# A change to a kernel

A Trainium2 kernel in Tile for eight cores. Each change is traced through the code before it is run; then its result is given, and at the end why.

## The reference

~~~python
import jax, jax.numpy as jnp
from jax import lax
import numpy as np
D_MODEL = 1024
BATCH = 1
SEQ = 1024
DEPTH = 1
MIX_WIDTH = D_MODEL
HGRN_WIDTH = MIX_WIDTH // 2
CONV_WIDTH = MIX_WIDTH - HGRN_WIDTH
HGRN_HEAD_DIM = 128
HGRN_HEADS = HGRN_WIDTH // HGRN_HEAD_DIM
CONV_GROUPS = 4
CONV_GROUP_DIM = CONV_WIDTH // CONV_GROUPS
CONV_TAPS = 3
CHUNK = 64
IN_COLS = 4 * HGRN_WIDTH + 3 * CONV_WIDTH
PEER_HEADS = 8
PEER_NKEYS = 128
PEER_EXPERTS = PEER_NKEYS * PEER_NKEYS
PEER_QDIM = 256
PEER_HALF = PEER_QDIM // 2
PEER_TOPK = 16
TOKEN_BLOCK = 128
EPS = 1e-6
kernel_name = "hymba_hgrn2_shortconv_peer_adaln"
def rmsnorm(x, w):
    xf = x.astype(jnp.float32)
    y = xf * lax.rsqrt(jnp.mean(xf * xf, axis=-1, keepdims=True) + EPS)
    return (y * w.astype(jnp.float32)).astype(x.dtype)
def group_rmsnorm(x, w, groups):
    shp = x.shape
    xg = x.reshape(shp[:-1] + (groups, shp[-1] // groups))
    return rmsnorm(xg, w.reshape(groups, shp[-1] // groups)).reshape(shp)
def hgrn2_chunkwise(q, k, v, log_f):
    B, H, S, DK = q.shape
    DV = v.shape[-1]
    n = S // CHUNK
    def to_chunks(t):
        return t.reshape(B, H, n, CHUNK, t.shape[-1]).transpose(2, 0, 1, 3, 4)
    qc, kc, vc, gc = to_chunks(q), to_chunks(k), to_chunks(v), to_chunks(log_f)
    causal = jnp.tril(jnp.ones((CHUNK, CHUNK), dtype=bool))[:, :, None]
    def step(state, inp):
        qb, kb, vb, gb = inp
        b = jnp.cumsum(gb, axis=2)
        diff = b[:, :, :, None, :] - b[:, :, None, :, :]
        decay = jnp.exp(jnp.where(causal, diff, -jnp.inf))
        scores = jnp.einsum('bhtd,bhsd,bhtsd->bhts', qb, kb, decay)
        o = (jnp.einsum('bhts,bhsv->bhtv', scores, vb)
             + jnp.einsum('bhtd,bhdv->bhtv', qb * jnp.exp(b), state))
        b_last = b[:, :, -1:, :]
        new_state = (jnp.exp(b_last[:, :, 0, :])[..., None] * state
                     + jnp.einsum('bhsd,bhsv->bhdv', kb * jnp.exp(b_last - b), vb))
        return new_state, o
    s0 = jnp.zeros((B, H, DK, DV), jnp.float32)
    _, o = lax.scan(step, s0, (qc, kc, vc, gc))
    return o.transpose(1, 2, 0, 3, 4).reshape(B, H, S, DV)
def hgrn2_group(p, lb, onorm_w):
    B, S, _ = p.shape
    pf = p.astype(jnp.float32)
    q, f_raw, i, g = jnp.split(pf, 4, axis=-1)
    f = lb + (1.0 - lb) * jax.nn.sigmoid(f_raw)
    log_f = jnp.log(f)
    k = (1.0 - lb) * jax.nn.sigmoid(-f_raw)
    def heads(t):
        return t.reshape(B, S, HGRN_HEADS, HGRN_HEAD_DIM).transpose(0, 2, 1, 3)
    o = hgrn2_chunkwise(heads(q), heads(k), heads(i), heads(log_f))
    o = o.transpose(0, 2, 1, 3).reshape(B, S, HGRN_WIDTH)
    o = group_rmsnorm(o, onorm_w, HGRN_HEADS) * jax.nn.silu(g)
    return o.astype(p.dtype)
def short_conv_group(p, conv_w, onorm_w):
    b_gate, c_gate, xin = jnp.split(p, 3, axis=-1)
    u = c_gate * xin
    y = lax.conv_general_dilated(
        u, conv_w[:, None, :].astype(u.dtype), window_strides=(1,),
        padding=[(CONV_TAPS - 1, 0)], dimension_numbers=('NWC', 'WIO', 'NWC'),
        feature_group_count=CONV_WIDTH)
    y = b_gate * y
    return group_rmsnorm(y, onorm_w, CONV_GROUPS)
def peer(h, w_query, sub_keys, expert_u, expert_v):
    B, S, D = h.shape
    hb = h.reshape(B * S // TOKEN_BLOCK, TOKEN_BLOCK, D)
    def block(xb):
        T = xb.shape[0]
        q = (xb @ w_query).reshape(T, PEER_HEADS, 2, PEER_HALF)
        s = jnp.einsum('thpk,hpnk->thpn', q, sub_keys).astype(jnp.float32)
        top_s, top_i = lax.top_k(s, PEER_TOPK)
        cand_s = top_s[:, :, 0, :, None] + top_s[:, :, 1, None, :]
        cand_i = top_i[:, :, 0, :, None] * PEER_NKEYS + top_i[:, :, 1, None, :]
        best_s, best_pos = lax.top_k(cand_s.reshape(T, PEER_HEADS, PEER_TOPK * PEER_TOPK), PEER_TOPK)
        idx = jnp.take_along_axis(cand_i.reshape(T, PEER_HEADS, PEER_TOPK * PEER_TOPK), best_pos, axis=-1)
        gate = jax.nn.softmax(best_s, axis=-1)
        u = expert_u[idx]
        v = expert_v[idx]
        act = jax.nn.gelu(jnp.einsum('td,thkd->thk', xb, u).astype(jnp.float32), approximate=False)
        return jnp.einsum('thk,thkd->td', (gate * act).astype(xb.dtype), v)
    return lax.map(block, hb).reshape(B, S, D)
def setup_float32(seed: int = 0) -> dict:
    key = jax.random.key(0)
    ks = jax.random.split(key, 17)
    f32 = jnp.float32
    D = D_MODEL
    return {
        "x": jax.random.normal(ks[0], (BATCH, SEQ, D), f32),
        "c": jax.random.normal(ks[1], (BATCH, D), f32),
        "w_ada": jax.random.normal(ks[2], (DEPTH, D, 6 * D), f32) * (0.5 * D ** -0.5),
        "b_ada": jax.random.normal(ks[3], (DEPTH, 6 * D), f32) * 0.02,
        "norm1_w": 1.0 + 0.02 * jax.random.normal(ks[4], (DEPTH, D), f32),
        "w_in": jax.random.normal(ks[5], (DEPTH, D, IN_COLS), f32) * D ** -0.5,
        "hgrn_lb_logits": jax.random.normal(ks[6], (DEPTH + 1, HGRN_WIDTH), f32) * 0.5,
        "hgrn_onorm_w": 1.0 + 0.02 * jax.random.normal(ks[7], (DEPTH, HGRN_WIDTH), f32),
        "conv_w": jax.random.normal(ks[8], (DEPTH, CONV_TAPS, CONV_WIDTH), f32) * CONV_TAPS ** -0.5,
        "conv_onorm_w": 1.0 + 0.02 * jax.random.normal(ks[9], (DEPTH, CONV_WIDTH), f32),
        "w_out": jax.random.normal(ks[10], (DEPTH, MIX_WIDTH, D), f32) * MIX_WIDTH ** -0.5,
        "norm2_w": 1.0 + 0.02 * jax.random.normal(ks[11], (DEPTH, D), f32),
        "peer_w_query": jax.random.normal(ks[12], (DEPTH, D, PEER_HEADS * PEER_QDIM), f32) * D ** -0.5,
        "peer_sub_keys": jax.random.normal(ks[13], (DEPTH, PEER_HEADS, 2, PEER_NKEYS, PEER_HALF), f32) * PEER_HALF ** -0.5,
        "peer_u": jax.random.normal(ks[14], (DEPTH, PEER_EXPERTS, D), f32) * D ** -0.5,
        "peer_v": jax.random.normal(ks[15], (DEPTH, PEER_EXPERTS, D), f32),
        "final_norm_w": 1.0 + 0.02 * jax.random.normal(ks[16], (D,), f32),
    }
def reference_float32(x, c, w_ada, b_ada, norm1_w, w_in, hgrn_lb_logits, hgrn_onorm_w, conv_w,
              conv_onorm_w, w_out, norm2_w, peer_w_query, peer_sub_keys, peer_u, peer_v,
              final_norm_w):
    lower_bounds = jnp.cumsum(jax.nn.softmax(hgrn_lb_logits.astype(jnp.float32), axis=0), axis=0)
    c_act = jax.nn.silu(c)
    for l in range(DEPTH):
        mod = (c_act @ w_ada[l] + b_ada[l])[:, None, :]
        shift1, scale1, gate1, shift2, scale2, gate2 = jnp.split(mod, 6, axis=-1)
        h = rmsnorm(x, norm1_w[l]) * (1.0 + scale1) + shift1
        proj = h @ w_in[l]
        y_a = hgrn2_group(proj[..., :4 * HGRN_WIDTH], lower_bounds[l], hgrn_onorm_w[l])
        y_b = short_conv_group(proj[..., 4 * HGRN_WIDTH:], conv_w[l], conv_onorm_w[l])
        mix = jnp.concatenate([y_a, y_b], axis=-1) @ w_out[l]
        x = x + gate1 * mix
        h = rmsnorm(x, norm2_w[l]) * (1.0 + scale2) + shift2
        x = x + gate2 * peer(h, peer_w_query[l], peer_sub_keys[l], peer_u[l], peer_v[l])
    return rmsnorm(x, final_norm_w)
_drawn_inputs = setup_float32
def setup_float32(seed=0):
    import zlib
    import numpy as np
    out = dict(_drawn_inputs(seed))
    spreads = {}
    factors = {'norm1_w': 3.2,
     'hgrn_onorm_w': 51.003,
     'conv_onorm_w': 117.301,
     'final_norm_w': 26.598,
     'norm2_w': 22.288}
    for name, (base, spread) in spreads.items():
        noise = np.random.default_rng([zlib.crc32(name.encode()), seed]).standard_normal(out[name].shape)
        drawn = base * np.exp(spread * noise) if base else spread * noise
        out[name] = __import__('jax').numpy.asarray(drawn.astype(out[name].dtype))
    for name, factor in factors.items():
        out[name] = (out[name] * factor).astype(out[name].dtype)
    return out
def setup_inputs():
    return {k: jnp.asarray(v).astype(jnp.bfloat16) for k, v in setup_float32(0).items()}
def reference(**inputs):
    out = reference_float32(**{k: v.astype(jnp.float32) for k, v in inputs.items()})
    return jax.tree.map(lambda v: v.astype(jnp.bfloat16), out)
~~~

## The kernel

This version passes the check below. Parts that the changes do not touch are left out, as marked.

~~~python
from contextlib import ExitStack
from concourse import mybir, bass
BF = mybir.dt.bfloat16
F32 = mybir.dt.float32
I32 = mybir.dt.int32
U16 = mybir.dt.uint16
ALU = mybir.AluOpType
ACT = mybir.ActivationFunctionType
AX = mybir.AxisListType
RG = [list(range(8))]
EPS = 1e-6
def input_shard_spec():
    ab = ("core_a", "core_b")
    abh = ("core_a", "core_b", "hbm")
    return {
        "hgrn_lb_logits": (None, ab),
        "hgrn_onorm_w": (None, ab),
        "conv_w": (None, None, ab),
        "conv_onorm_w": (None, ab),
        "peer_w_query": (None, None, abh),
        "peer_sub_keys": (None, abh, None, None, None),
        "peer_u": (None, abh, None),
        "peer_v": (None, abh, None),
    }
def after(tc, later, earlier, sync=False):
    cls = mybir.DependencyClass.Sync if sync else mybir.DependencyClass.NoSync
    tc.add_manual_dep(later.ins, earlier.ins.name, mybir.DependencyInfo(cls, mybir.DependencyReason.DATA), reason="order")
def exchange(tc, out, in_, pattern, rearrange=False):
    with tc.collective(replica_groups=RG, shared_outs=[out], sems=1) as cc:
        (sem,) = cc.sems
        kw = {"rearrange": pattern} if rearrange else {"repeat": pattern}
        inc = cc.remote_dma_broadcast_einops(out, in_, remote_sem=sem, **kw)
        cc.wait_inc(sem, inc, acquire=[out])
AG = "R p f -> S p R f"
A2A = "R p S f -> S p R f"
def kernel(tc, ins, outs):
    nc = tc.nc
    V, S, G, T = nc.vector, nc.scalar, nc.gpsimd, nc.tensor
    pid = nc.partition_id()
    head = pid // 2
    half = pid % 2
    slot = pid * half
    def act(out, in_, f, **kw):
        return S.activation(out, in_, f, **kw)
    P = tc.sbuf_pool(name="persist", bufs=1)
    PS = tc.psum_pool(name="ps", bufs=1)
    with P as per, PS as psp, ExitStack() as regions:
        EN = mybir.EngineType
        regions.enter_context(tc.manual_schedule(engines={EN.PE, EN.DVE, EN.Activation}))
        def bank(dt=F32, shape=(128, 512), tag="A", bufs=5):
            return psp.tile(list(shape), dt, name="bk" + tag, tag=tag, bufs=bufs)
        def tbank(shape, dt):
            return psp.tile(list(shape), dt, name="tb", tag="T", bufs=3)
        identf = per.tile([128, 128], F32, name="identf")
        ident = per.tile([128, 128], BF, name="ident")
        ones = per.tile([128, 128], BF, name="ones")
        onesf = per.tile([128, 128], F32, name="onesf")
        iota0 = per.tile([128, 128], BF, name="iota0")
        iota1 = per.tile([128, 128], BF, name="iota1")
        iotai = per.tile([128, 4, 128], I32, name="iotai")
# ... lines 61 to 63 left out
        G.affine_select(out=identf[:], in_=onesf[:], pattern=[[-1, 128]], compare_op=ALU.is_equal,
                        fill=0.0, base=0, channel_multiplier=1)
        G.affine_select(out=ident[:], in_=ones[:], pattern=[[-1, 128]], compare_op=ALU.is_equal,
                        fill=0.0, base=0, channel_multiplier=1)
# ... lines 68 to 70 left out
        epst = per.tile([128, 2], F32, name="epst")
        V.memset(epst[:, 0:1], 1024 * EPS)
        V.memset(epst[:, 1:2], 128 * EPS)
        def rsqrt(out, in_, col):
            act(out, in_, ACT.Ln, bias=epst[:, col:col + 1])
            act(out, out, ACT.Exp, scale=-0.5)
        UT = [per.tile([128, 8, 128], BF, name=f"UT{e}", tag=f"uv{e}") for e in range(16)]
        wq = per.tile([128, 8, 256], BF, name="wq")
        keysT = per.tile([128, 2, 128], BF, name="keysT")
        vT1 = per.tile([128, 10], F32, name="vT1")
        vT = per.tile([128, 33], F32, name="vT")
        modA = per.tile([128, 8, 2], F32, name="modA")
        modB = per.tile([128, 8, 4], F32, name="modB")
        a2 = per.tile([128, 8], F32, name="a2")
        g2bc = per.tile([128, 1024], F32, name="g2bc")
        fwg = per.tile([128, 256], F32, name="fwg")
        blk = per.tile([128, 128], F32, name="blk")
        x1T = per.tile([128, 8, 128], F32, name="x1T")
        h2T = per.tile([128, 2, 8, 64], BF, name="h2T")
        with tc.sbuf_pool(name="front", bufs=1) as fr:
            vec1 = fr.tile([10, 128], BF, name="vec1")
            vecs = fr.tile([33, 128], BF, name="vecs")
            wadaA = fr.tile([128, 8, 256], BF, name="wadaA")
            wadaB = fr.tile([128, 8, 512], BF, name="wadaB", tag="wb")
            xh = fr.tile([128, 4, 1024], BF, name="xh", tag="xh")
            win = fr.tile([128, 8, 7, 128], BF, name="win")
            xo = fr.tile([128, 1024], BF, name="xo")
            keys = fr.tile([128, 2, 128], BF, name="keys")
            wout = fr.tile([128, 8, 1024], BF, name="wout")
            r128 = lambda ap: ap.rearrange("o (r c) -> (o r) c", c=128)
            wa = ins["w_ada"][0].rearrange("(k p) n -> p k n", p=128)
            S.dma_start(out=vec1[0:8, :], in_=r128(ins["c"][:, :]))
            S.dma_start(out=vec1[8:10, :], in_=r128(ins["b_ada"][:, bass.ds(pid * 256, 256)]))
            for q in range(2):
                nc.sync.dma_start(out=wadaA[:, 4 * q:4 * q + 4, :], in_=wa[:, 4 * q:4 * q + 4, bass.ds(pid * 256, 256)])
            for t in range(4):
                nc.sync.dma_start(out=xh[:, t, :], in_=ins["x"][0, bass.ds(half * 512 + t * 128, 128), :])
            vecB = fr.tile([4, 128], BF, name="vecB")
            for lo_, n_, src in ((0, 8, r128(ins["norm1_w"][:, :])), (8, 8, r128(ins["norm2_w"][:, :])),
                                 (16, 2, ins["hgrn_lb_logits"][:, :]), (18, 1, ins["hgrn_onorm_w"][:, :]),
                                 (19, 3, ins["conv_w"][0]), (22, 1, ins["conv_onorm_w"][:, :]),
                                 (23, 8, ins["final_norm_w"][:].rearrange("(r c) -> r c", c=128))):
                nc.sync.dma_start(out=vecs[lo_:lo_ + n_, :], in_=src)
            nc.sync.dma_start(out=vecB[:], in_=r128(ins["b_ada"][:, bass.ds(2048 + pid * 512, 512)]))
            queue = []
            def paced(out, in_, depth):
                d = nc.sync.dma_start(out=out, in_=in_)
                if len(queue) >= depth:
                    after(tc, d, queue[-depth], sync=True)
                queue.append(d)
                return d
            def late_loads(gate):
                for b in (1, 2, 0, 5, 6, 4, 3):
                    src = ins["w_in"][0, :, bass.ds(head * 128 + 512 * b, 128)]
                    d = nc.sync.dma_start(out=win[:, :, b, :], in_=src.rearrange("(k p) c -> p k c", p=128))
                    after(tc, d, gate, sync=True)
                    queue.append(d)
                for q in range(4):
                    paced(wadaB[:, 2 * q:2 * q + 2, :], wa[:, 2 * q:2 * q + 2, bass.ds(2048 + pid * 512, 512)], 4)
                wo = ins["w_out"][0].rearrange("(k p) d -> p k d", p=128)
                for q in range(8):
                    paced(wout[:, q, :], wo[:, q, :], 4)
            def last_loads(gate):
                for s in range(2):
                    d = paced(xo[64 * s:64 * s + 64, :], ins["x"][0, bass.ds(pid * 64 + 512 * s, 64), :], 3)
                    after(tc, d, gate, sync=True)
                ustage = []
                for e in range(16):
                    u = fr.tile([128, 1024], BF, name="ust", tag="ust", bufs=5)
                    paced(u[:], ins["peer_u"][0, e * 128:(e + 1) * 128, :], 3)
                    ustage.append(u)
                    if e == 7:
                        paced(wq[:], ins["peer_w_query"][0].rearrange("(k p) n -> p k n", p=128), 3)
                        paced(keys[:], ins["peer_sub_keys"][0, 0].rearrange("z n k -> n z k"), 3)
                return ustage
            tv1 = tbank([128, 10], BF)
            T.transpose(tv1[:], vec1[:], ident[0:10, 0:10])
            V.tensor_copy(vT1[:], tv1[:])
            cact = fr.tile([128, 8], BF, name="cact")
            ce = fr.tile([128, 8], F32, name="ce")
# ... lines 151 to 154 left out
            def modulation(w, cols, bias, out):
                mp = bank(shape=(128, cols), tag="T", bufs=3)
                for n in range(cols):
                    for k in range(8):
                        T.matmul(mp[:, n:n + 1], lhsT=w[:, k, n * 128:(n + 1) * 128], rhs=cact[:, k:k + 1],
                                 start=(k == 0), stop=(k == 7))
                mine = fr.tile([128, cols], F32, name=f"mine{cols}")
                gate = V.tensor_add(mine[:], mp[:], bias)
                exchange(tc, out, mine[:], AG)
                return gate
            ss = fr.tile([128, 4], F32, name="ss")
            rs = fr.tile([128, 4], F32, name="rs")
            junk = fr.tile([128, 1024], BF, name="junk")
            junk2 = fr.tile([128, 1024], BF, name="junk2")
            hi = fr.tile([128, 4, 128], BF, name="hi")
            lo = fr.tile([128, 4, 128], BF, name="lo")
            dg = fr.tile([128, 4, 128], F32, name="dg")
            def sumsq(t):
                if t % 2 == 0:
                    act(junk[:], xh[:, t, :], ACT.Square, accum_out=ss[:, t:t + 1])
                else:
                    V.scalar_tensor_tensor(junk2[:], xh[:, t, :], 1.0, xh[:, t, :], op0=ALU.mult, op1=ALU.mult, accum_out=ss[:, t:t + 1])
            def scales(t):
                rsqrt(rs[:, t:t + 1], ss[:, t:t + 1], 0)
                V.tensor_scalar(dg[:, t, :], identf[:], rs[:, t:t + 1], 32.0, op0=ALU.mult, op1=ALU.mult)
                V.tensor_copy(hi[:, t, :], dg[:, t, :])
                V.tensor_sub(lo[:, t, :], dg[:, t, :], hi[:, t, :])
# ... lines 182 to 193 left out
            tv = tbank([128, 31], BF)
            T.transpose(tv[:], vecs[0:31, :], ident[0:31, 0:31])
            V.tensor_copy(vT[:, 0:31], tv[:])
            a1 = fr.tile([128, 8], F32, name="a1")
            V.scalar_tensor_tensor(a1[:], modfA[:, 8:16], 1.0, vT[:, 0:8], op0=ALU.add, op1=ALU.mult)
            hT = fr.tile([128, 8, 512], BF, name="hT")
            for d in range(8):
                pt = bank()
                for t in range(4):
                    o = pt[:, t * 128:(t + 1) * 128]
                    w = xh[:, t, d * 128:(d + 1) * 128]
                    T.matmul(o, lhsT=w, rhs=hi[:, t, :], start=True, stop=False)
                    T.matmul(o, lhsT=w, rhs=lo[:, t, :], start=False, stop=True)
                if d % 2:
                    V.tensor_scalar(hT[:, d, :], pt[:], a1[:, d:d + 1], modfA[:, d:d + 1], op0=ALU.mult, op1=ALU.add)
                else:
                    act(hT[:, d, :], pt[:], ACT.Identity, scale=a1[:, d:d + 1], bias=modfA[:, d:d + 1])
            regions.close()
            regions.enter_context(tc.manual_schedule(engines={EN.PE}))
            lbd = fr.tile([128, 2], F32, name="lbd")
            V.tensor_sub(lbd[:, 0:1], vT[:, 17:18], vT[:, 16:17])
            V.tensor_sub(lbd[:, 1:2], vT[:, 16:17], vT[:, 17:18])
            act(lbd[:, 0:2], lbd[:, 0:2], ACT.Exp)
            V.tensor_scalar(lbd[:, 0:2], lbd[:, 0:2], 1.0, None, op0=ALU.add)
            V.reciprocal(lbd[:, 0:2], lbd[:, 0:2])
            lb, oml = lbd[:, 0:1], lbd[:, 1:2]
            won = fr.tile([128, 2], F32, name="won")
            r128f = float(128.0 ** 0.5)
            V.tensor_scalar(won[:, 0:1], vT[:, 18:19], r128f, None, op0=ALU.mult)
            V.tensor_scalar(won[:, 1:2], vT[:, 22:23], r128f, None, op0=ALU.mult)
            scanm = fr.tile([128, 8, 64], F32, name="scanm")
            V.memset(scanm[:], 1.0)
            V.memset(scanm[:, :, 0:1], 0.0)
            cmask = fr.tile([128, 64], F32, name="cmask")
            for z in range(2):
                G.affine_select(out=cmask[64 * z:64 * z + 64, :], in_=onesf[64 * z:64 * z + 64, 0:64], pattern=[[1, 64]],
                                compare_op=ALU.is_ge, fill=0.0, base=0, channel_multiplier=-1)
            def project(b):
                p = bank()
                for k in range(8):
                    T.matmul(p[:], lhsT=win[:, k, b, :], rhs=hT[:, k, :], start=(k == 0), stop=(k == 7))
                return p
            f512 = lambda name, dt=F32: fr.tile([128, 512], dt, name=name, tag="x", bufs=13) if dt == F32 else fr.tile([128, 512], dt, name=name)
# ... lines 237 to 251 left out
            dec = fr.tile([128, 8], F32, name="dec")
            act(dec[:], blf, ACT.Exp)
            pv = bank()
            for t in range(4):
# ... lines 256 to 258 left out
            vt = fr.tile([128, 4, 128], BF, name="vt")
# ... lines 260 to 266 left out
            bcum = fr.tile([128, 9], F32, name="bcum")
# ... lines 268 to 281 left out
            def flip(src, name):
                dst = fr.tile([128, 4, 128], BF, name=name)
                tk = tbank([128, 4, 128], BF)
                for t in range(4):
                    T.transpose(tk[:, t, :], src[:, t * 128:(t + 1) * 128], ident[:])
                V.tensor_copy(dst[:], tk[:])
                return dst
            kdT = flip(kdb, "kdT")
            kvp = [bank() for _ in range(2)]
            for c in range(8):
                z, t = c % 2, c // 2
                T.matmul(kvp[z][:, t * 128:(t + 1) * 128], lhsT=kdT[64 * z:64 * z + 64, t, :], rhs=vt[64 * z:64 * z + 64, t, :],
                         start=True, stop=True)
            keT = flip(keb, "keT")
            pse = bank(shape=(128, 128), tag="T", bufs=3)
            for t in range(4):
                T.matmul(pse[:], lhsT=keT[:, t, :], rhs=vt[:, t, :], start=(t == 0), stop=(t == 3))
            send = fr.tile([128, 128], BF, name="send")
            sent = S.copy(send[:], pse[:])
            sg9 = fr.tile([128, 9, 128], BF, name="sg9")
            V.memset(sg9[:, 0, :], 0.0)
            exchange(tc, sg9[:, 1:9, :], send[:], AG)
            ustage = last_loads(sent)
            px = project(6)
            up = fr.tile([128, 514], F32, name="up")
            V.tensor_mul(up[:, 2:514], px[:], csb[:])
            utail = fr.tile([128, 2], F32, name="utail")
            V.tensor_copy(utail[:], up[:, 512:514])
            ug = fr.tile([128, 9, 2], F32, name="ug")
            V.memset(ug[:, 0, :], 0.0)
            exchange(tc, ug[:, 1:9, :], utail[:], AG)
            st = fr.tile([128, 7, 128], F32, name="st")
            stb = fr.tile([128, 7, 128], BF, name="stb")
            V.tensor_copy(st[:, 0, :], kvp[0][:, 0:128])
            for c in range(1, 7):
                z, t = c % 2, c // 2
                V.scalar_tensor_tensor(st[:, c, :], st[:, c - 1, :], dec[:, c:c + 1], kvp[z][:, t * 128:(t + 1) * 128],
                                       op0=ALU.mult, op1=ALU.add)
            S.copy(stb[:], st[:])
            sin = fr.tile([128, 128], BF, name="sin")
            S.copy(sin[:], sg9[:, bass.ds(slot, 1), :].rearrange("p a b -> p (a b)"))
            e1 = f512("e1")
            G.tensor_tensor(e1[:].rearrange("p (c i s) -> p c i s", c=8, i=4), b4, bmid.to_broadcast([128, 8, 4, 16]), op=ALU.subtract)
            act(e1[:], e1[:], ACT.Exp)
            qt = f512("qt", BF)
            V.tensor_mul(qt[:], e1[:], qs[:])
            eb = f512("eb")
            act(eb[:], bb[:], ACT.Exp)
            qd = f512("qd", BF)
            V.tensor_mul(qd[:], eb[:], qs[:])
            act(bx[:], bx[:], ACT.Exp)
            qx = f512("qx", BF)
            V.tensor_mul(qx[:], bx[:], qs[:])
            kt = fr.tile([128, 4, 8, 64], BF, name="kt", tag="kt")
            G.memset(kt[:], 0.0)
            k3 = kk[:].rearrange("p (c s) -> p c s", c=8)
            for i in range(4):
                n = 16 * (i + 1)
                kdf = f512("kdf")[:].rearrange("p (c s) -> p c s", c=8)
                G.tensor_tensor(kdf[:, :, 0:n], bmid[:, :, i, :].to_broadcast([128, 8, n]), b3[:, :, 0:n], op=ALU.subtract)
                act(kdf[:, :, 0:n], kdf[:, :, 0:n], ACT.Exp)
                V.tensor_mul(kt[:, i, :, 0:n], kdf[:, :, 0:n], k3[:, :, 0:n])
            def flips():
                for e in range(16):
                    for q in range(2):
                        tp = tbank([128, 4, 128], BF)
                        for j in range(4):
                            T.transpose(tp[:, j, :], ustage[e][:, (4 * q + j) * 128:(4 * q + j + 1) * 128], ident[:])
                        dst = UT[e][:, 4 * q:4 * q + 4, :]
                        if q:
                            V.tensor_copy(dst, tp[:])
                        else:
                            S.copy(dst, tp[:])
                        yield
            table = flips()
            def flip_table(n):
                for _ in range(n):
                    next(table, None)
# ... lines 360 to 365 left out
            vTB = fr.tile([128, 4], F32, name="vTB")
            V.tensor_copy(vTB[:], tvB[:])
            modulation(wadaB, 4, vTB[:], modB[:])
            dgs = fr.tile([128, 2, 8, 128], F32, name="dgs", tag="wb")
            dgg, dgw = dgs[:, 0], dgs[:, 1]
            identb = identf[:].unsqueeze(1).to_broadcast([128, 8, 128])
            selc = fr.tile([128, 4, 32, 4], F32, name="selc")
            V.tensor_copy(up[:, 0:2], ug[:, bass.ds(slot, 1), :].rearrange("p a b -> p (a b)"))
            yc = f512("yc")
            act(yc[:], up[:, 0:512], ACT.Copy, scale=vT[:, 19:20])
            V.scalar_tensor_tensor(yc[:], up[:, 1:513], vT[:, 20:21], yc[:], op0=ALU.mult, op1=ALU.add)
            V.scalar_tensor_tensor(yc[:], up[:, 2:514], vT[:, 21:22], yc[:], op0=ALU.mult, op1=ALU.add)
            V.tensor_mul(yc[:], yc[:], bsb[:])
            sq = f512("sq", BF)
            act(sq[:], yc[:], ACT.Square)
            psc = bank()
# ... lines 382 to 386 left out
            sc = fr.tile([128, 4, 128], BF, name="sc")
# ... lines 388 to 396 left out
            yT1 = fr.tile([128, 8, 64], BF, name="yT1")
            V.scalar_tensor_tensor(yT1[:].rearrange("p a b -> p (a b)"), yc[:], won[:, 1:2], rc[:], op0=ALU.mult, op1=ALU.mult)
            yr1 = fr.tile([128, 8, 64], BF, name="yr1")
# ... lines 400 to 404 left out
            for c in range(1, 8):
                T.matmul(po[:, c * 64:(c + 1) * 64], lhsT=stb[:, c - 1, :], rhs=qd[:, c * 64:(c + 1) * 64], start=False, stop=False)
            T.matmul(po[:], lhsT=sin[:], rhs=qx[:], start=False, stop=True)
            gs = f512("gs")
            ge = f512("ge")
            V.tensor_scalar(ge[:], pg[:], -40.0, None, op0=ALU.max)
            act(ge[:], ge[:], ACT.Exp, scale=-1.0)
# ... lines 412 to 422 left out
            yT0 = fr.tile([128, 8, 64], BF, name="yT0")
            V.tensor_mul(yT0[:].rearrange("p a b -> p (a b)"), os_[:], ro[:])
            yr0 = fr.tile([128, 8, 64], BF, name="yr0")
            exchange(tc, yr0[:], yT0[:], A2A, rearrange=True)
            V.scalar_tensor_tensor(a2[:], modfB[:, 16:24], 1.0, vT[:, 8:16], op0=ALU.add, op1=ALU.mult)
            V.tensor_scalar(a2[:], a2[:], 32.0, None, op0=ALU.mult)
            xoT = fr.tile([128, 8, 128], BF, name="xoT")
            for q in range(2):
# ... lines 431 to 434 left out
            sq2 = fr.tile([128, 8, 128], BF, name="sq2")
            zx = fr.tile([128, 2, 8, 128], F32, name="zx", tag="xh")
            x1a = zx[:, 0]
            pm = [bank() for _ in range(2)]
            def mix(yr, kb, first):
                for d in range(8):
                    for h in range(4):
                        T.matmul(pm[d // 4][:, d % 4 * 128:d % 4 * 128 + 128], lhsT=wout[:, kb + h, d * 128:(d + 1) * 128],
                                 rhs=yr[:, 2 * h:2 * h + 2, :], start=(first and d % 4 == 0 and h == 0),
                                 stop=(not first and d % 4 == 3 and h == 3))
# ... lines 445 to 452 left out
            pss = psp.tile([128, 128], F32, name="pss", tag="A", bufs=5)
# ... lines 454 to 459 left out
            r2 = fr.tile([128, 128], F32, name="r2")
# ... lines 461 to 468 left out
            for j in range(2):
                T.transpose(tpk[:, j, :], keys[:, j, :], ident[:])
            S.copy(keysT[:], tpk[:])
            G.tensor_tensor(dgg, identb, modfB[:, 24:32].unsqueeze(2).to_broadcast([128, 8, 128]), op=ALU.mult)
            G.tensor_tensor(dgw, identb, vT[:, 23:31].unsqueeze(2).to_broadcast([128, 8, 128]), op=ALU.mult)
            G.memset(selc[:], 0.0)
# ... lines 475 to 489 left out
            x1r = fr.tile([128, 1024], F32, name="x1r", tag="kt")
            scr = nc.dram_tensor("x1scr", [128, 1024], F32)
            for q in range(2):
                px1 = bank()
                for j in range(4):
                    T.transpose(px1[:, j * 128:(j + 1) * 128], x1T[:, 4 * q + j, :], identf[:])
                S.copy(x1r[:, q * 512:(q + 1) * 512], px1[:])
            nc.sync.dma_start(out=scr[:, :], in_=x1r[:])
        with tc.sbuf_pool(name="late", bufs=1, reuse_waits="tile") as lt:
            hAt = lt.tile([128, 2, 8, 512], BF, name="hAt")
# ... lines 500 to 503 left out
            W = lt.tile([128, 16, 8, 8, 16], BF, name="W")
            Wv = lambda i, s: W[:, i, 4 * s:4 * s + 4].rearrange("p q r t -> p r q t")
            Gr = [lt.tile([128, 8, 16, 64], BF, name=f"Gr{s}") for s in range(2)]
            def gemm1():
                for s in range(2):
                    for i in range(16):
                        pa = bank()
                        for k in range(8):
                            T.matmul(pa[:], lhsT=UT[i][:, k, :], rhs=hrhs(s, k), start=(k == 0), stop=(k == 7))
                        yield act(Wv(i, s), pa[:].rearrange("p (r q t) -> p r q t", r=8, q=4), ACT.Gelu)
            units = gemm1()
            def run(n):
                m = None
                for _ in range(n):
                    m = next(units, None) or m
                return m
            def gated(s):
                for q in range(4):
                    w = W[:, :, 4 * s + q].rearrange("p i r t -> p r i t")
                    V.tensor_mul(w, w, Gr[s][:, :, :, 16 * q:16 * q + 16])
            with tc.sbuf_pool(name="route", bufs=1, reuse_waits="tile") as rt:
                qT = rt.tile([128, 2, 8, 2, 64], BF, name="qT", tag="ohj", bufs=2)
                sp = rt.tile([128, 16, 128], F32, name="sp")
# ... lines 527 to 540 left out
                tv16 = rt.tile([128, 16, 16], F32, name="tv16")
# ... lines 542 to 545 left out
                ki = rt.tile([128, 16, 16], I32, name="ki")
                kf = rt.tile([128, 8, 2, 16], F32, name="kf")
# ... lines 548 to 552 left out
                C = rt.tile([128, 8, 50], F32, name="C")
                E = rt.tile([128, 8, 50], F32, name="E")
# ... lines 555 to 563 left out
                C2 = rt.tile([128, 8, 50], F32, name="C2", tag="c2")
                tt = rt.tile([128, 8, 16], F32, name="tt")
# ... lines 566 to 569 left out
                mask = rt.tile([128, 8, 50], F32, name="mask")
                V.tensor_tensor(mask[:], C[:], tt[:, :, 15:16].to_broadcast([128, 8, 50]), op=ALU.is_ge)
                pe = rt.tile([128, 8, 50], F32, name="pe", tag="c2")
# ... lines 573 to 575 left out
                z = rt.tile([128, 8, 1], F32, name="z")
                V.tensor_reduce(z[:], pe[:], axis=AX.X, op=ALU.add)
                V.reciprocal(z[:], z[:])
                key = rt.tile([128, 8, 50], F32, name="key")
# ... lines 580 to 583 left out
                sk = rt.tile([128, 8, 16], F32, name="sk")
# ... lines 585 to 588 left out
                skr = rt.tile([128, 8, 16], F32, name="skr")
                exchange(tc, skr[:], sk[:], A2A, rearrange=True)
                pair = rt.tile([128, 3, 128], BF, name="pair")
                hi16 = skr[:].bitcast(I32).rearrange("p h a -> p (h a)")
                pi = rt.tile([128, 2, 128], I32, name="pi")
# ... lines 594 to 597 left out
                pT = rt.tile([128, 3, 128, 2], BF, name="pT")
# ... lines 599 to 603 left out
                Gs = [rt.tile([128, 8, 16, 64], BF, name=f"Gs{s}", tag="g", bufs=2) for s in range(2)]
                two = lambda ap: ap.rearrange("p t (a z) -> p t a z", z=2)
                io = [t[:].rearrange("p (a z) -> p a z", z=2).unsqueeze(1).to_broadcast([128, 16, 64, 2]) for t in (iota1, iota0)]
                for s in range(2):
                    for b in range(4):
                        tb = slice(s * 64 + b * 16, s * 64 + b * 16 + 16)
                        idx = [pT[:, n, tb, :].unsqueeze(2).to_broadcast([128, 16, 64, 2]) for n in range(3)]
                        ohi = rt.tile([128, 16, 128], BF, name="ohi", tag="ohi", bufs=2)
                        ohj = rt.tile([128, 16, 128], BF, name="ohj", tag="ohj", bufs=2)
# ... lines 613 to 632 left out
            Vt = [per.tile([128, 1024], BF, name=f"V{i}", tag=f"uv{i}") for i in range(16)]
            for i in range(16):
                nc.sync.dma_start(out=Vt[i][:], in_=ins["peer_v"][0, i * 128:(i + 1) * 128, :])
            with tc.sbuf_pool(name="outp", bufs=1, reuse_waits="tile") as ot:
                x1g = ot.tile([128, 4, 256], F32, name="x1g")
                x1h = ot.tile([128, 2, 4, 256], BF, name="x1h")
# ... lines 639 to 643 left out
                def gather_sum(g, sl):
                    pr = bank(shape=(128, 256), tag="T", bufs=3)
                    for z in range(2):
                        T.matmul(pr[sl], lhsT=ident[sl, sl], rhs=x1h[sl, z, g, :], start=(z == 0), stop=False)
                    for r in range(8):
                        T.matmul(pr[sl], lhsT=ident[sl, sl], rhs=rcv[g][sl, r, :], start=False, stop=(r == 7))
                    tmp = ot.tile([128, 256], F32, name="tmp", tag="tmp", bufs=2)
                    ssq = ot.tile([128, 2], F32, name="ssq", tag="ssq", bufs=2)
                    act(tmp[sl], pr[sl], ACT.Square, accum_out=ssq[sl, 0:1])
                    state["s"] = (g, sl, pr, ssq)
                def norm_out():
                    g, sl, pr, ssq = state.pop("s")
                    pss2 = psp.tile([128, 1], F32, name="pss2", tag="T", bufs=3)
                    T.matmul(pss2[sl], lhsT=blk[sl, sl], rhs=ssq[sl, 0:1], start=True, stop=True)
                    act(ssq[sl, 1:2], pss2[sl], ACT.Ln, bias=epst[sl, 0:1])
                    act(ssq[sl, 1:2], ssq[sl, 1:2], ACT.Exp, scale=-0.5)
                    fo = ot.tile([128, 256], BF, name="fo", tag="fo", bufs=2)
                    V.scalar_tensor_tensor(fo[sl], pr[sl], ssq[sl, 1:2], fwg[sl], op0=ALU.mult, op1=ALU.mult)
                    fa = ot.tile([128, 8, 256], BF, name="fa", tag="fa", bufs=2)
                    exchange(tc, fa[sl], fo[sl], AG)
                    nc.sync.dma_start(out=ov[g // 2, g % 2, sl], in_=fa[sl])
                full, low, high = slice(0, 128), slice(0, 64), slice(64, 128)
                pending = {2: (0, full), 4: (1, full), 6: (2, full), 7: (3, low)}
                for q in range(8):
                    g, n = q // 2, q % 2
                    if n == 0:
                        rc_ = ot.tile([128, 8, 256], BF, name="rcv", tag="rcv", bufs=2)
                        rcv.append(rc_)
                    snd = ot.tile([128, 1024], BF, name="snd", tag="snd", bufs=3)
# ... lines 673 to 692 left out
~~~

## The check

Each version is built for the chip and then run in the instruction-level simulator with its race detector on. The run must end, and the outputs must be finite and agree with the reference within bounds. A version can fail by a data race, a semaphore race, a deadlock, NaN or inf, wrong values, a read of memory that it has not written, or a refusal by the build. The simulator fills memory that was never written with NaN and refuses most reads of bytes that still belong to an earlier tile. Tile gives a tile its slot at its first write; tiles of one tag take their slots in the order in which the code first writes them, while other ready work may be reordered; a deadlock over slots is found when the kernel is built.

## Change 1, to the kernel above

~~~diff
--- before.py
+++ after.py
@@ -46,7 +46,7 @@
     PS = tc.psum_pool(name="ps", bufs=1)
     with P as per, PS as psp, ExitStack() as regions:
         EN = mybir.EngineType
-        regions.enter_context(tc.manual_schedule(engines={EN.PE, EN.DVE, EN.Activation}))
+        regions.enter_context(tc.manual_schedule(engines={EN.PE, EN.DVE, EN.Activation, EN.Pool}))
         def bank(dt=F32, shape=(128, 512), tag="A", bufs=5):
             return psp.tile(list(shape), dt, name="bk" + tag, tag=tag, bufs=bufs)
         def tbank(shape, dt):
@@ -77,8 +77,8 @@
         UT = [per.tile([128, 8, 128], BF, name=f"UT{e}", tag=f"uv{e}") for e in range(16)]
         wq = per.tile([128, 8, 256], BF, name="wq")
         keysT = per.tile([128, 2, 128], BF, name="keysT")
-        vT1 = per.tile([128, 10], F32, name="vT1")
-        vT = per.tile([128, 33], F32, name="vT")
+        vT1 = per.tile([128, 20], F32, name="vT1")
+        vT = per.tile([128, 21], F32, name="vT")
         modA = per.tile([128, 8, 2], F32, name="modA")
         modB = per.tile([128, 8, 4], F32, name="modB")
         a2 = per.tile([128, 8], F32, name="a2")
@@ -88,8 +88,8 @@
         x1T = per.tile([128, 8, 128], F32, name="x1T")
         h2T = per.tile([128, 2, 8, 64], BF, name="h2T")
         with tc.sbuf_pool(name="front", bufs=1) as fr:
-            vec1 = fr.tile([10, 128], BF, name="vec1")
-            vecs = fr.tile([33, 128], BF, name="vecs")
+            vec1 = fr.tile([20, 128], BF, name="vec1")
+            vecs = fr.tile([21, 128], BF, name="vecs")
             wadaA = fr.tile([128, 8, 256], BF, name="wadaA")
             wadaB = fr.tile([128, 8, 512], BF, name="wadaB", tag="wb")
             xh = fr.tile([128, 4, 1024], BF, name="xh", tag="xh")
@@ -101,17 +101,16 @@
             wa = ins["w_ada"][0].rearrange("(k p) n -> p k n", p=128)
             S.dma_start(out=vec1[0:8, :], in_=r128(ins["c"][:, :]))
             S.dma_start(out=vec1[8:10, :], in_=r128(ins["b_ada"][:, bass.ds(pid * 256, 256)]))
+            S.dma_start(out=vec1[10:18, :], in_=r128(ins["norm1_w"][:, :]))
+            S.dma_start(out=vec1[18:20, :], in_=ins["hgrn_lb_logits"][:, :])
             for q in range(2):
                 nc.sync.dma_start(out=wadaA[:, 4 * q:4 * q + 4, :], in_=wa[:, 4 * q:4 * q + 4, bass.ds(pid * 256, 256)])
             for t in range(4):
                 nc.sync.dma_start(out=xh[:, t, :], in_=ins["x"][0, bass.ds(half * 512 + t * 128, 128), :])
             vecB = fr.tile([4, 128], BF, name="vecB")
-            for lo_, n_, src in ((0, 8, r128(ins["norm1_w"][:, :])), (8, 8, r128(ins["norm2_w"][:, :])),
-                                 (16, 2, ins["hgrn_lb_logits"][:, :]), (18, 1, ins["hgrn_onorm_w"][:, :]),
-                                 (19, 3, ins["conv_w"][0]), (22, 1, ins["conv_onorm_w"][:, :]),
-                                 (23, 8, ins["final_norm_w"][:].rearrange("(r c) -> r c", c=128))):
-                nc.sync.dma_start(out=vecs[lo_:lo_ + n_, :], in_=src)
-            nc.sync.dma_start(out=vecB[:], in_=r128(ins["b_ada"][:, bass.ds(2048 + pid * 512, 512)]))
+            small = ((0, 8, r128(ins["norm2_w"][:, :])), (8, 1, ins["hgrn_onorm_w"][:, :]),
+                     (9, 3, ins["conv_w"][0]), (12, 1, ins["conv_onorm_w"][:, :]),
+                     (13, 8, ins["final_norm_w"][:].rearrange("(r c) -> r c", c=128)))
             queue = []
             def paced(out, in_, depth):
                 d = nc.sync.dma_start(out=out, in_=in_)
@@ -125,6 +124,10 @@
                     d = nc.sync.dma_start(out=win[:, :, b, :], in_=src.rearrange("(k p) c -> p k c", p=128))
                     after(tc, d, gate, sync=True)
                     queue.append(d)
+                    if b == 0:
+                        for lo_, n_, v_ in small:
+                            nc.sync.dma_start(out=vecs[lo_:lo_ + n_, :], in_=v_)
+                        nc.sync.dma_start(out=vecB[:], in_=r128(ins["b_ada"][:, bass.ds(2048 + pid * 512, 512)]))
                 for q in range(4):
                     paced(wadaB[:, 2 * q:2 * q + 2, :], wa[:, 2 * q:2 * q + 2, bass.ds(2048 + pid * 512, 512)], 4)
                 wo = ins["w_out"][0].rearrange("(k p) d -> p k d", p=128)
@@ -143,8 +146,8 @@
                         paced(wq[:], ins["peer_w_query"][0].rearrange("(k p) n -> p k n", p=128), 3)
                         paced(keys[:], ins["peer_sub_keys"][0, 0].rearrange("z n k -> n z k"), 3)
                 return ustage
-            tv1 = tbank([128, 10], BF)
-            T.transpose(tv1[:], vec1[:], ident[0:10, 0:10])
+            tv1 = tbank([128, 20], BF)
+            T.transpose(tv1[:], vec1[:], ident[0:20, 0:20])
             V.tensor_copy(vT1[:], tv1[:])
             cact = fr.tile([128, 8], BF, name="cact")
             ce = fr.tile([128, 8], F32, name="ce")
@@ -191,36 +194,30 @@
             sumsq(3)
             scales(2)
             scales(3)
-            tv = tbank([128, 31], BF)
-            T.transpose(tv[:], vecs[0:31, :], ident[0:31, 0:31])
-            V.tensor_copy(vT[:, 0:31], tv[:])
             a1 = fr.tile([128, 8], F32, name="a1")
-            V.scalar_tensor_tensor(a1[:], modfA[:, 8:16], 1.0, vT[:, 0:8], op0=ALU.add, op1=ALU.mult)
+            V.scalar_tensor_tensor(a1[:], modfA[:, 8:16], 1.0, vT1[:, 10:18], op0=ALU.add, op1=ALU.mult)
             hT = fr.tile([128, 8, 512], BF, name="hT")
-            for d in range(8):
-                pt = bank()
-                for t in range(4):
-                    o = pt[:, t * 128:(t + 1) * 128]
+            pts = [bank() if d < 5 else bank(tag="T", bufs=3) for d in range(8)]
+            for t in range(4):
+                for d in range(8):
+                    o = pts[d][:, t * 128:(t + 1) * 128]
                     w = xh[:, t, d * 128:(d + 1) * 128]
                     T.matmul(o, lhsT=w, rhs=hi[:, t, :], start=True, stop=False)
                     T.matmul(o, lhsT=w, rhs=lo[:, t, :], start=False, stop=True)
+            for d in range(8):
                 if d % 2:
-                    V.tensor_scalar(hT[:, d, :], pt[:], a1[:, d:d + 1], modfA[:, d:d + 1], op0=ALU.mult, op1=ALU.add)
+                    V.tensor_scalar(hT[:, d, :], pts[d][:], a1[:, d:d + 1], modfA[:, d:d + 1], op0=ALU.mult, op1=ALU.add)
                 else:
-                    act(hT[:, d, :], pt[:], ACT.Identity, scale=a1[:, d:d + 1], bias=modfA[:, d:d + 1])
+                    act(hT[:, d, :], pts[d][:], ACT.Identity, scale=a1[:, d:d + 1], bias=modfA[:, d:d + 1])
             regions.close()
-            regions.enter_context(tc.manual_schedule(engines={EN.PE}))
+            regions.enter_context(tc.manual_schedule(engines={EN.PE, EN.Pool}))
             lbd = fr.tile([128, 2], F32, name="lbd")
-            V.tensor_sub(lbd[:, 0:1], vT[:, 17:18], vT[:, 16:17])
-            V.tensor_sub(lbd[:, 1:2], vT[:, 16:17], vT[:, 17:18])
+            V.tensor_sub(lbd[:, 0:1], vT1[:, 19:20], vT1[:, 18:19])
+            V.tensor_sub(lbd[:, 1:2], vT1[:, 18:19], vT1[:, 19:20])
             act(lbd[:, 0:2], lbd[:, 0:2], ACT.Exp)
             V.tensor_scalar(lbd[:, 0:2], lbd[:, 0:2], 1.0, None, op0=ALU.add)
             V.reciprocal(lbd[:, 0:2], lbd[:, 0:2])
             lb, oml = lbd[:, 0:1], lbd[:, 1:2]
-            won = fr.tile([128, 2], F32, name="won")
-            r128f = float(128.0 ** 0.5)
-            V.tensor_scalar(won[:, 0:1], vT[:, 18:19], r128f, None, op0=ALU.mult)
-            V.tensor_scalar(won[:, 1:2], vT[:, 22:23], r128f, None, op0=ALU.mult)
             scanm = fr.tile([128, 8, 64], F32, name="scanm")
             V.memset(scanm[:], 1.0)
             V.memset(scanm[:, :, 0:1], 0.0)
@@ -251,6 +248,29 @@
             blf = blast.rearrange("p c o -> p (c o)")
             dec = fr.tile([128, 8], F32, name="dec")
             act(dec[:], blf, ACT.Exp)
+            def qside():
+                e1 = f512("e1")
+                G.tensor_tensor(e1[:].rearrange("p (c i s) -> p c i s", c=8, i=4), b4, bmid.to_broadcast([128, 8, 4, 16]), op=ALU.subtract)
+                act(e1[:], e1[:], ACT.Exp)
+                qt = f512("qt", BF)
+                V.tensor_mul(qt[:], e1[:], qs[:])
+                eb = f512("eb")
+                act(eb[:], bb[:], ACT.Exp)
+                qd = f512("qd", BF)
+                V.tensor_mul(qd[:], eb[:], qs[:])
+                act(bx[:], bx[:], ACT.Exp)
+                qx = f512("qx", BF)
+                V.tensor_mul(qx[:], bx[:], qs[:])
+                kt = fr.tile([128, 4, 8, 64], BF, name="kt", tag="kt")
+                G.memset(kt[:], 0.0)
+                k3 = kk[:].rearrange("p (c s) -> p c s", c=8)
+                for i in range(4):
+                    n = 16 * (i + 1)
+                    kdf = f512("kdf")[:].rearrange("p (c s) -> p c s", c=8)
+                    G.tensor_tensor(kdf[:, :, 0:n], bmid[:, :, i, :].to_broadcast([128, 8, n]), b3[:, :, 0:n], op=ALU.subtract)
+                    act(kdf[:, :, 0:n], kdf[:, :, 0:n], ACT.Exp)
+                    V.tensor_mul(kt[:, i, :, 0:n], kdf[:, :, 0:n], k3[:, :, 0:n])
+                return qt, qd, qx, kt
             pv = bank()
             for t in range(4):
                 for k in range(8):
@@ -286,30 +306,35 @@
                     T.transpose(tk[:, t, :], src[:, t * 128:(t + 1) * 128], ident[:])
                 V.tensor_copy(dst[:], tk[:])
                 return dst
+            tv = tbank([128, 21], BF)
+            T.transpose(tv[:], vecs[:], ident[0:21, 0:21])
+            V.tensor_copy(vT[:], tv[:])
+            won = fr.tile([128, 2], F32, name="won")
+            r128f = float(128.0 ** 0.5)
+            V.tensor_scalar(won[:, 0:1], vT[:, 8:9], r128f, None, op0=ALU.mult)
+            V.tensor_scalar(won[:, 1:2], vT[:, 12:13], r128f, None, op0=ALU.mult)
             kdT = flip(kdb, "kdT")
             kvp = [bank() for _ in range(2)]
             for c in range(8):
                 z, t = c % 2, c // 2
                 T.matmul(kvp[z][:, t * 128:(t + 1) * 128], lhsT=kdT[64 * z:64 * z + 64, t, :], rhs=vt[64 * z:64 * z + 64, t, :],
                          start=True, stop=True)
+            px = project(6)
+            up = fr.tile([128, 514], F32, name="up")
+            V.tensor_mul(up[:, 2:514], px[:], csb[:])
             keT = flip(keb, "keT")
             pse = bank(shape=(128, 128), tag="T", bufs=3)
             for t in range(4):
                 T.matmul(pse[:], lhsT=keT[:, t, :], rhs=vt[:, t, :], start=(t == 0), stop=(t == 3))
-            send = fr.tile([128, 128], BF, name="send")
-            sent = S.copy(send[:], pse[:])
-            sg9 = fr.tile([128, 9, 128], BF, name="sg9")
-            V.memset(sg9[:, 0, :], 0.0)
+            send = fr.tile([128, 132], BF, name="send")
+            sent = S.copy(send[:, 0:128], pse[:])
+            V.tensor_copy(send[:, 128:130], up[:, 512:514])
+            V.tensor_sub(send[:, 130:132], up[:, 512:514], send[:, 128:130])
+            sg9 = fr.tile([128, 9, 132], BF, name="sg9")
+            G.memset(sg9[:, 0, :], 0.0)
+            qt, qd, qx, kt = qside()
             exchange(tc, sg9[:, 1:9, :], send[:], AG)
             ustage = last_loads(sent)
-            px = project(6)
-            up = fr.tile([128, 514], F32, name="up")
-            V.tensor_mul(up[:, 2:514], px[:], csb[:])
-            utail = fr.tile([128, 2], F32, name="utail")
-            V.tensor_copy(utail[:], up[:, 512:514])
-            ug = fr.tile([128, 9, 2], F32, name="ug")
-            V.memset(ug[:, 0, :], 0.0)
-            exchange(tc, ug[:, 1:9, :], utail[:], AG)
             st = fr.tile([128, 7, 128], F32, name="st")
             stb = fr.tile([128, 7, 128], BF, name="stb")
             V.tensor_copy(st[:, 0, :], kvp[0][:, 0:128])
@@ -318,29 +343,8 @@
                 V.scalar_tensor_tensor(st[:, c, :], st[:, c - 1, :], dec[:, c:c + 1], kvp[z][:, t * 128:(t + 1) * 128],
                                        op0=ALU.mult, op1=ALU.add)
             S.copy(stb[:], st[:])
-            sin = fr.tile([128, 128], BF, name="sin")
+            sin = fr.tile([128, 132], BF, name="sin")
             S.copy(sin[:], sg9[:, bass.ds(slot, 1), :].rearrange("p a b -> p (a b)"))
-            e1 = f512("e1")
-            G.tensor_tensor(e1[:].rearrange("p (c i s) -> p c i s", c=8, i=4), b4, bmid.to_broadcast([128, 8, 4, 16]), op=ALU.subtract)
-            act(e1[:], e1[:], ACT.Exp)
-            qt = f512("qt", BF)
-            V.tensor_mul(qt[:], e1[:], qs[:])
-            eb = f512("eb")
-            act(eb[:], bb[:], ACT.Exp)
-            qd = f512("qd", BF)
-            V.tensor_mul(qd[:], eb[:], qs[:])
-            act(bx[:], bx[:], ACT.Exp)
-            qx = f512("qx", BF)
-            V.tensor_mul(qx[:], bx[:], qs[:])
-            kt = fr.tile([128, 4, 8, 64], BF, name="kt", tag="kt")
-            G.memset(kt[:], 0.0)
-            k3 = kk[:].rearrange("p (c s) -> p c s", c=8)
-            for i in range(4):
-                n = 16 * (i + 1)
-                kdf = f512("kdf")[:].rearrange("p (c s) -> p c s", c=8)
-                G.tensor_tensor(kdf[:, :, 0:n], bmid[:, :, i, :].to_broadcast([128, 8, n]), b3[:, :, 0:n], op=ALU.subtract)
-                act(kdf[:, :, 0:n], kdf[:, :, 0:n], ACT.Exp)
-                V.tensor_mul(kt[:, i, :, 0:n], kdf[:, :, 0:n], k3[:, :, 0:n])
             def flips():
                 for e in range(16):
                     for q in range(2):
@@ -370,11 +374,11 @@
             dgg, dgw = dgs[:, 0], dgs[:, 1]
             identb = identf[:].unsqueeze(1).to_broadcast([128, 8, 128])
             selc = fr.tile([128, 4, 32, 4], F32, name="selc")
-            V.tensor_copy(up[:, 0:2], ug[:, bass.ds(slot, 1), :].rearrange("p a b -> p (a b)"))
+            V.tensor_add(up[:, 0:2], sin[:, 128:130], sin[:, 130:132])
             yc = f512("yc")
-            act(yc[:], up[:, 0:512], ACT.Copy, scale=vT[:, 19:20])
-            V.scalar_tensor_tensor(yc[:], up[:, 1:513], vT[:, 20:21], yc[:], op0=ALU.mult, op1=ALU.add)
-            V.scalar_tensor_tensor(yc[:], up[:, 2:514], vT[:, 21:22], yc[:], op0=ALU.mult, op1=ALU.add)
+            act(yc[:], up[:, 0:512], ACT.Copy, scale=vT[:, 9:10])
+            V.scalar_tensor_tensor(yc[:], up[:, 1:513], vT[:, 10:11], yc[:], op0=ALU.mult, op1=ALU.add)
+            V.scalar_tensor_tensor(yc[:], up[:, 2:514], vT[:, 11:12], yc[:], op0=ALU.mult, op1=ALU.add)
             V.tensor_mul(yc[:], yc[:], bsb[:])
             sq = f512("sq", BF)
             act(sq[:], yc[:], ACT.Square)
@@ -404,7 +408,7 @@
                 T.matmul(po[:, t * 128:(t + 1) * 128], lhsT=vt[:, t, :], rhs=sc[:, t, :], start=(t == 0), stop=False)
             for c in range(1, 8):
                 T.matmul(po[:, c * 64:(c + 1) * 64], lhsT=stb[:, c - 1, :], rhs=qd[:, c * 64:(c + 1) * 64], start=False, stop=False)
-            T.matmul(po[:], lhsT=sin[:], rhs=qx[:], start=False, stop=True)
+            T.matmul(po[:], lhsT=sin[:, 0:128], rhs=qx[:], start=False, stop=True)
             gs = f512("gs")
             ge = f512("ge")
             V.tensor_scalar(ge[:], pg[:], -40.0, None, op0=ALU.max)
@@ -424,7 +428,7 @@
             V.tensor_mul(yT0[:].rearrange("p a b -> p (a b)"), os_[:], ro[:])
             yr0 = fr.tile([128, 8, 64], BF, name="yr0")
             exchange(tc, yr0[:], yT0[:], A2A, rearrange=True)
-            V.scalar_tensor_tensor(a2[:], modfB[:, 16:24], 1.0, vT[:, 8:16], op0=ALU.add, op1=ALU.mult)
+            V.scalar_tensor_tensor(a2[:], modfB[:, 16:24], 1.0, vT[:, 0:8], op0=ALU.add, op1=ALU.mult)
             V.tensor_scalar(a2[:], a2[:], 32.0, None, op0=ALU.mult)
             xoT = fr.tile([128, 8, 128], BF, name="xoT")
             for q in range(2):
@@ -470,7 +474,7 @@
                 T.transpose(tpk[:, j, :], keys[:, j, :], ident[:])
             S.copy(keysT[:], tpk[:])
             G.tensor_tensor(dgg, identb, modfB[:, 24:32].unsqueeze(2).to_broadcast([128, 8, 128]), op=ALU.mult)
-            G.tensor_tensor(dgw, identb, vT[:, 23:31].unsqueeze(2).to_broadcast([128, 8, 128]), op=ALU.mult)
+            G.tensor_tensor(dgw, identb, vT[:, 13:21].unsqueeze(2).to_broadcast([128, 8, 128]), op=ALU.mult)
             G.memset(selc[:], 0.0)
             for c in range(4):
                 G.memset(selc[:, c, :, c:c + 1], 32.0)
@@ -495,6 +499,8 @@
                     T.transpose(px1[:, j * 128:(j + 1) * 128], x1T[:, 4 * q + j, :], identf[:])
                 S.copy(x1r[:, q * 512:(q + 1) * 512], px1[:])
             nc.sync.dma_start(out=scr[:, :], in_=x1r[:])
+        regions.close()
+        regions.enter_context(tc.manual_schedule(engines={EN.PE}))
         with tc.sbuf_pool(name="late", bufs=1, reuse_waits="tile") as lt:
             hAt = lt.tile([128, 2, 8, 512], BF, name="hAt")
             hA = [hAt[:, s] for s in range(2)]
~~~

### Trace

1. Hunks in order.
 - `manual_schedule` gains `EN.Pool` in the first region.
 - `vT1` goes 10 to 20 columns, `vT` 33 to 21, `vec1` 10 to 20 rows, `vecs` 33 to 21 rows.
 - `norm1_w` and `hgrn_lb_logits` load into `vec1[10:20]`; the other small loads move into `late_loads` at `b == 0`.
 - `tv1` is 20 wide; the early `tv` transpose goes; `a1` reads `vT1[:, 10:18]`.
 - `pts` holds eight PSUM banks, 5 of tag A and 3 of tag T, with the `t` loop outside.
 - The second region is PE and Pool; `lbd` reads `vT1`; `won` moves down.
 - `qside()` wraps the query-side code and is called before the state exchange.
 - `tv` returns before `kdT`; `px` and `up` move before `keT`.
 - `send`, `sg9` and `sin` are 132 wide and carry the conv tail; `utail`, `ug` and one exchange go.
 - Indices into `vT` are renumbered; the region reverts to PE after the front pool.

2. Small vectors, first transpose. Who writes all 20 rows of `vec1`? `c` fills 0:8, `b_ada` 8:10, `norm1_w` 10:18 and `hgrn_lb_logits` 18:20. That last input is sharded by four on 512 columns, so it is [2, 128] and fits. `T.transpose(tv1[:], vec1[:], ident[0:20, 0:20])` contracts 20 partitions into [128, 20], and the copy fills `vT1` whole. `a1` takes 10:18, the norm weights. `lbd[:, 0:1]` was column 17 minus 16 and is now 19 minus 18: logits row 1 minus row 0, as before.

3. Second transpose. Rows of `vecs`: 0:8 `norm2_w`, 8 `hgrn_onorm_w`, 9:12 `conv_w`, 12 `conv_onorm_w`, 13:21 `final_norm_w`. That makes 21 rows, all written, so `vecs[:]` holds no unwritten row. The width 21 is odd with 2-byte elements; the Trainium skill says such a PE transpose zeroes the half-word after the last element. That half-word is column 21 of the padded bank, outside the tile and unread.
 Consumers: `won` uses 8 and 12, the conv taps 9, 10, 11, `a2` uses 0:8, `dgw` uses 13:21. Each matches its row. `won` is first read in the printed code at `yT1`, after its new place.

4. Does moving the loads leave `vecs` or `vecB` unwritten? The loop tuple `(1, 2, 0, 5, 6, 4, 3)` contains 0 exactly once, so the block runs once per call. The call to `late_loads` is in left-out lines; it must precede `tv`, because it also fills `win`, which `project` reads. The variable `v_` does not overwrite `src`. These DMAs do not enter `queue`, so `paced` still indexes the same members.

5. PSUM in `pts`. Is the total legal? Five A slots and three T slots of [128, 512] fp32 are eight banks of 2 KiB, the whole of PSUM, and both tags are already at those counts. PE runs in code order: first trip t=0, d=0 writes columns 0:128 of bank 0; d=7 writes the third T bank; t=1 returns to bank 0.
 Could `start=True` at t=1 destroy the t=0 columns? The Trainium skill says that flag clears the written-bits of the bank, not the data. The `hi`/`lo` pair of t=0 is finished and nothing accumulates there again. Between the `hi` and `lo` matmuls of a pair no other matmul goes to that bank. The last trip, t=3 d=7, is the same.

6. Can the eight banks be obtained? Printed earlier T tiles are `tv1`, read by `V.tensor_copy`, and `mp`, read by `V.tensor_add`; both reads come earlier in code and need nothing from `pts`. Evacuation follows d=0..7, with odd on DVE and even on ACT, then `project` takes A slots as they are released. `a1` waits on the modulation exchange, which does not need these matmuls. No cycle is seen.

7. `px` earlier. Tag A order was `kvp[0]`, `kvp[1]`, `px`, with only T tiles (`keT`, `pse`) after `kvp`. Now it is again `kvp[0]`, `kvp[1]`, `px`; the slot sequence is unchanged. `V.tensor_mul(up[:, 2:514], px[:], csb[:])` needs `csb`, which no printed line between the old and new places creates, so it already exists. `win[:, :, 6, :]` is loaded under the earlier gate, not `sent`, so PE waiting for it before `keT` cannot wait on `last_loads(sent)`.

8. `qside` slots. The fp32 `f512` tiles share tag "x" with 13 slots. Order before: `e1`, `eb`, four `kdf`. No other printed x tile lies between the new and old call, so the order is the same. New constraint: Pool runs in code order, so a `kdf` write that waits for a slot could now hold up the exchange if it goes through Pool. Does any release need that exchange?
 `e1` is read by `qt`, `eb` by `qd`, each `kdf` by its `kt` product, all inside `qside`. `csb` is read by `up`, now before the call. One such reader printed after the exchange is `yc` times `bsb`; but `yc` is an x tile following `kdf`, so a `kdf` waiting on `bsb` would already have stopped the old code, whose x order is identical. The suspicion closes. The names `b4`, `bmid`, `b3`, `bx`, `kk`, `qs` come from left-out lines before the call, since no printed line between call and old site makes them.

9. Pool in code order elsewhere. The masks, `e1`, `kt`, `kdf`, `dgg`, `dgw`, `selc` each read producers earlier in code; `dgs` on tag "wb" takes the slot of `wadaB`, whose matmuls come earlier. Exchanges occur in the same code order on all eight cores, and each core's send depends only on earlier lines. `regions.close()` followed by `enter_context` is the pattern already used once.

10. The merged exchange. Writers of `send`: ACT fills 0:128, DVE 128:130 from `up[:, 512:514]`, DVE 130:132 with the fp32 value minus the bf16 one. All 132 columns are written. `sg9` row 0 is zeroed by Pool in SBUF, which is legal, and rows 1:9 arrive as [128, 8, 132]. `S.copy(sin[:], sg9[:, bass.ds(slot, 1), :])` gives [128, 132].
 With pid 0, slot is 0: zeros. With pid 3, slot is 3: row 3 is rank 2, the same head's first half. With pid 7, slot is 7: rank 6. For even pid the zeros serve as left padding.
 `V.tensor_add(up[:, 0:2], sin[:, 128:130], sin[:, 130:132])` rebuilds the tail as high plus low, about 16 bits, into fp32, before `yc` reads `up`. `lhsT=sin[:, 0:128]` keeps the matmul at 128 columns. The removed `ug` had only this reader.

11. Space grows by tens of bytes in `sg9`, `send`, `sin` and `vT1`, and shrinks by `ug`, `utail` and `vT`. No sum is needed.

12. Weighing. No certain fault was found. The riskiest new access is the strict Pool order with `qside` ahead of the state exchange; it closes on the unchanged x order and on `csb` being consumed before the call. Second is the eight-bank `pts`, closed by its earlier T readers. What remains open is left-out code with slot holders or `vT` indices not visible. The forecast is that the version passes.

Verdict before the run: it passes the check (chance of passing: 82 in 100).

### Result

The version passed the check.

## Why change 1 passed

A near version produced NaN or inf:

~~~text
concourse.bass_interp.WorkerFailure: Worker process crashed during simulation: 3 (exit code 1)
Worker 3 raised bass_rust.NonfiniteError: send_508 has 1 nan elements, 0.005918560606060606%
~~~

From that version to this one:

~~~diff
--- before.py
+++ after.py
@@ -329,5 +329,6 @@
             send = fr.tile([128, 132], BF, name="send")
             sent = S.copy(send[:, 0:128], pse[:])
-            V.tensor_copy(send[:, 128:132].bitcast(F32), up[:, 512:514])
+            V.tensor_copy(send[:, 128:130], up[:, 512:514])
+            V.tensor_sub(send[:, 130:132], up[:, 512:514], send[:, 128:130])
             sg9 = fr.tile([128, 9, 132], BF, name="sg9")
             G.memset(sg9[:, 0, :], 0.0)
@@ -374,5 +375,5 @@
             identb = identf[:].unsqueeze(1).to_broadcast([128, 8, 128])
             selc = fr.tile([128, 4, 32, 4], F32, name="selc")
-            V.tensor_copy(up[:, 0:2], sin[:, 128:132].bitcast(F32))
+            V.tensor_add(up[:, 0:2], sin[:, 128:130], sin[:, 130:132])
             yc = f512("yc")
             act(yc[:], up[:, 0:512], ACT.Copy, scale=vT[:, 9:10])
~~~

The place most easily broken is the conv tail sharing the bf16 message with the state. `send` is [128, 132] BF and the exchange reads `send[:]` with no bitcast, so every 4-byte value placed in columns 128:132 is also judged, and multicast, as two bf16 elements.

The near version wrote `send[:, 128:132].bitcast(F32)`. The low 16 bits of an fp32 number are arbitrary mantissa bits; read as bf16 they are NaN whenever the exponent field is all ones and the mantissa is not zero. The message fits this: `send_508 has 1 nan elements, 0.005918560606060606%`, and 1 / (128 × 132) = 1 / 16896 is that percentage. It names no column. Columns 0:128 are written by the same line in the version that passed, and the high half of a finite fp32 number is finite as bf16, so the element is the low half of one tail value on worker 3.

The passing lines keep each element a real bf16 number: `V.tensor_copy(send[:, 128:130], up[:, 512:514])` stores the rounded value, and `V.tensor_sub(send[:, 130:132], up[:, 512:514], send[:, 128:130])` the rounded remainder. Both are finite for finite, ordinary `up`, and `V.tensor_add(up[:, 0:2], sin[:, 128:130], sin[:, 130:132])` rebuilds the tail.

The message does not state the rule that the checker tests an operand's elements in the dtype of the view through which it is read; its percentage, which counts one element in 16896 bf16 elements, fits that rule, since the exchange reads `send[:]` with no bitcast.

On a chip. No chip run of this version is shown, and a pass in the simulator leaves that open.

The trace in hindsight. The forecast was right. Step 10 decided the exchange: it found all 132 columns of `send` written and the tail rebuilt "as high plus low". It did not ask whether each element is finite as bf16, which is what the near version got wrong. Step 12 instead ranked the Pool order with `qside` as the riskiest access. Step 4 rested on a left-out call to `late_loads`, and step 8 on left-out definitions of `b4`, `bmid`, `bx` and others. The pass settles, for the build and the simulator, the doubts over the x slots, the eight `pts` banks and unseen `vT` indices.

To carry over. When fp32 values are packed into a bf16 tile to share one message that is read as bf16, check that every bf16 element is finite in its own right: a bitcast leaves arbitrary low halves, a rounded value plus remainder does not.
